# Order of the pending query-head transposes and the first score units in the windowed GQA mixer (layer 1)

A Trainium2 kernel in Tile, reviewed for correctness before it was run.

## The reference

~~~python
import jax, jax.numpy as jnp
from jax import lax
import numpy as np
D_MODEL = 1024
BATCH = 1
SEQ = 256
DEPTH = 2
N_MIXERS = 3
D_HEAD = 64
ROT_DIM = D_HEAD // 4
ROPE_THETA = 500000.0
D_FF = 2816
PLE_DIM = 256
RMS_EPS = 1e-6
NEG_INF = -1e30
N_NORMS = 8
A_PAIRS = ((128, 1), (512, 4), (2048, 16))
A_HEADS = 8
A_BLOCK = 64
B_HEADS = 16
B_KV_HEADS = 4
B_RADIUS = 128
B_BLOCK = 128
C_HEADS = 16
GRID_W = 64
NA_ROWS = 8
NA_COLS = 16
NA_QC = 16
NA_KC = 2 * NA_QC
kernel_name = "hybrid_dilated_swa_natten_macaron"
def rms_norm(x, g):
    x32 = x.astype(jnp.float32)
    y = x32 * lax.rsqrt(jnp.mean(x32 * x32, axis=-1, keepdims=True) + RMS_EPS)
    return (y * g.astype(jnp.float32)).astype(x.dtype)
def swiglu(x, wi, wo):
    gate, up = jnp.split(x @ wi, 2, axis=-1)
    return (jax.nn.silu(gate) * up) @ wo
def rope_tables(seq):
    pos = jnp.arange(seq, dtype=jnp.float32)
    inv = ROPE_THETA ** (-jnp.arange(0, ROT_DIM, 2, dtype=jnp.float32) / ROT_DIM)
    ang = pos[:, None] * inv[None, :]
    return jnp.cos(ang), jnp.sin(ang)
def apply_rope(x, cos, sin):
    shape = (cos.shape[0],) + (1,) * (x.ndim - 3) + (cos.shape[1],)
    c = cos.reshape(shape).astype(x.dtype)
    s = sin.reshape(shape).astype(x.dtype)
    half = ROT_DIM // 2
    x1, x2, rest = x[..., :half], x[..., half:ROT_DIM], x[..., ROT_DIM:]
    return jnp.concatenate([x1 * c - x2 * s, x2 * c + x1 * s, rest], axis=-1)
def band_attention(q, k, v, radius, block, sink=None):
    n, length, hk, grp, dh = q.shape
    nb = -(-length // block)
    pad = nb * block - length
    qb = jnp.pad(q, ((0, 0), (0, pad), (0, 0), (0, 0), (0, 0))).reshape(n, nb, block, hk, grp, dh)
    def three_blocks(a):
        a = jnp.pad(a, ((0, 0), (block, pad + block), (0, 0), (0, 0))).reshape(n, nb + 2, block, hk, dh)
        return jnp.concatenate([a[:, :-2], a[:, 1:-1], a[:, 2:]], axis=2)
    kb, vb = three_blocks(k), three_blocks(v)
    qpos = jnp.arange(nb * block).reshape(nb, block)
    kpos = jnp.arange(nb)[:, None] * block - block + jnp.arange(3 * block)[None, :]
    rel = kpos[:, None, :] - qpos[:, :, None]
    valid = (jnp.abs(rel) <= radius) & (kpos[:, None, :] >= 0) & (kpos[:, None, :] < length)
    s = jnp.einsum('nbqhgd,nbkhd->nbhgqk', qb, kb).astype(jnp.float32) * (dh ** -0.5)
    s = jnp.where(valid[None, :, None, None], s, NEG_INF)
    m = jnp.max(s, axis=-1)
    if sink is not None:
        sk = sink.astype(jnp.float32)[None, None, :, :, None]
        m = jnp.maximum(m, sk)
    pr = jnp.exp(s - m[..., None])
    den = jnp.sum(pr, axis=-1)
    if sink is not None:
        den = den + jnp.exp(sk - m)
    o = jnp.einsum('nbhgqk,nbkhd->nbqhgd', pr.astype(v.dtype), vb)
    o = o / jnp.transpose(den, (0, 1, 4, 2, 3))[..., None]
    lse = jnp.transpose(m + jnp.log(den), (0, 1, 4, 2, 3))
    o = o.reshape(n, nb * block, hk, grp, dh)[:, :length].astype(q.dtype)
    lse = lse.reshape(n, nb * block, hk, grp)[:, :length]
    return o, lse
def dilated_mixer(h, wqkv, wo, cos, sin):
    b, s, _ = h.shape
    ng = len(A_PAIRS)
    qkv = (h @ wqkv).reshape(b, s, 3, ng, A_HEADS, D_HEAD)
    q = apply_rope(qkv[:, :, 0], cos, sin)
    k = apply_rope(qkv[:, :, 1], cos, sin)
    v = qkv[:, :, 2]
    outs, lses = [], []
    for g, (window, dil) in enumerate(A_PAIRS):
        sub = s // dil
        def to_sub(a):
            return a.reshape(b, sub, dil, A_HEADS, D_HEAD).transpose(0, 2, 1, 3, 4).reshape(b * dil, sub, A_HEADS, D_HEAD)
        o, lse = band_attention(to_sub(q[:, :, g])[:, :, :, None], to_sub(k[:, :, g]), to_sub(v[:, :, g]),
                                window // (2 * dil), A_BLOCK)
        o = o[:, :, :, 0].reshape(b, dil, sub, A_HEADS, D_HEAD).transpose(0, 2, 1, 3, 4).reshape(b, s, A_HEADS, D_HEAD)
        lse = lse[..., 0].reshape(b, dil, sub, A_HEADS).transpose(0, 2, 1, 3).reshape(b, s, A_HEADS)
        outs.append(o)
        lses.append(lse)
    wts = jax.nn.softmax(jnp.stack(lses, axis=0), axis=0)
    o = jnp.sum(wts[..., None] * jnp.stack(outs, axis=0).astype(jnp.float32), axis=0).astype(h.dtype)
    return o.reshape(b, s, A_HEADS * D_HEAD) @ wo
def window_gqa_mixer(h, wqkv, wo, sink, cos, sin):
    b, s, _ = h.shape
    grp = B_HEADS // B_KV_HEADS
    qkv = h @ wqkv
    q = qkv[..., :B_HEADS * D_HEAD].reshape(b, s, B_HEADS, D_HEAD)
    k = qkv[..., B_HEADS * D_HEAD:(B_HEADS + B_KV_HEADS) * D_HEAD].reshape(b, s, B_KV_HEADS, D_HEAD)
    v = qkv[..., (B_HEADS + B_KV_HEADS) * D_HEAD:].reshape(b, s, B_KV_HEADS, D_HEAD)
    q = apply_rope(q, cos, sin).reshape(b, s, B_KV_HEADS, grp, D_HEAD)
    k = apply_rope(k, cos, sin)
    o, _ = band_attention(q, k, v, B_RADIUS, B_BLOCK, sink.reshape(B_KV_HEADS, grp))
    return o.reshape(b, s, B_HEADS * D_HEAD) @ wo
def neighbourhood_mixer(h, wqkv, wo, rpb):
    b, s, _ = h.shape
    rows = s // GRID_W
    kh = min(NA_ROWS, rows)
    ncb = GRID_W // NA_QC
    qkv = (h @ wqkv).reshape(b, rows, GRID_W, 3, C_HEADS, D_HEAD)
    q = qkv[:, :, :, 0] * (D_HEAD ** -0.5)
    k, v = qkv[:, :, :, 1], qkv[:, :, :, 2]
    qcol = np.arange(GRID_W).reshape(ncb, NA_QC)
    kstart = np.clip(np.arange(ncb) * NA_QC - NA_COLS // 2, 0, GRID_W - NA_KC)
    kcol = kstart[:, None] + np.arange(NA_KC)[None, :]
    cstart = np.clip(qcol - NA_COLS // 2, 0, GRID_W - NA_COLS)
    col_valid = (kcol[:, None, :] >= cstart[..., None]) & (kcol[:, None, :] < cstart[..., None] + NA_COLS)
    dc_idx = np.clip(kcol[:, None, :] - qcol[:, :, None] + NA_COLS - 1, 0, 2 * NA_COLS - 2)
    kc = k[:, :, kcol]
    vc = v[:, :, kcol]
    def row_fn(r):
        rs = jnp.clip(r - kh // 2, 0, rows - kh)
        kw = lax.dynamic_slice_in_dim(kc, rs, kh, axis=1)
        vw = lax.dynamic_slice_in_dim(vc, rs, kh, axis=1)
        qr = lax.dynamic_index_in_dim(q, r, axis=1, keepdims=False).reshape(b, ncb, NA_QC, C_HEADS, D_HEAD)
        sc = jnp.einsum('bnqhd,bjnchd->bhnqjc', qr, kw).astype(jnp.float32)
        dr_idx = rs + jnp.arange(kh) - r + NA_ROWS - 1
        bias = rpb[:, dr_idx][:, :, dc_idx].transpose(0, 2, 3, 1, 4)
        sc = sc + bias.astype(jnp.float32)[None]
        sc = jnp.where(col_valid[None, None, :, :, None, :], sc, NEG_INF)
        pr = jax.nn.softmax(sc.reshape(b, C_HEADS, ncb, NA_QC, kh * NA_KC), axis=-1)
        pr = pr.reshape(b, C_HEADS, ncb, NA_QC, kh, NA_KC).astype(vw.dtype)
        o = jnp.einsum('bhnqjc,bjnchd->bnqhd', pr, vw)
        return o.reshape(b, GRID_W, C_HEADS * D_HEAD)
    out = lax.map(row_fn, jnp.arange(rows))
    return out.transpose(1, 0, 2, 3).reshape(b, s, C_HEADS * D_HEAD) @ wo
def setup_inputs(seed: int = 0) -> dict:
    key = jax.random.key(seed)
    ks = jax.random.split(key, 16)
    f32 = jnp.float32
    def dense(k, shape, fan_in):
        return jax.random.normal(k, shape, f32) * (fan_in ** -0.5)
    n_a = len(range(0, DEPTH, N_MIXERS))
    n_b = len(range(1, DEPTH, N_MIXERS))
    n_c = len(range(2, DEPTH, N_MIXERS))
    ng = len(A_PAIRS)
    return {
        "x": jax.random.normal(ks[0], (BATCH, SEQ, D_MODEL), f32),
        "p": jax.random.normal(ks[1], (DEPTH, BATCH, SEQ, PLE_DIM), f32),
        "norm_g": 1.0 + 0.02 * jax.random.normal(ks[2], (DEPTH, N_NORMS, D_MODEL), f32),
        "ffn_wi": dense(ks[3], (DEPTH, 2, D_MODEL, 2 * D_FF), D_MODEL),
        "ffn_wo": dense(ks[4], (DEPTH, 2, D_FF, D_MODEL), D_FF),
        "ple_proj": dense(ks[5], (DEPTH, PLE_DIM, D_MODEL), PLE_DIM),
        "ple_gate": dense(ks[6], (DEPTH, D_MODEL, D_MODEL), D_MODEL),
        "a_wqkv": dense(ks[7], (n_a, D_MODEL, 3 * ng * A_HEADS * D_HEAD), D_MODEL),
        "a_wo": dense(ks[8], (n_a, A_HEADS * D_HEAD, D_MODEL), A_HEADS * D_HEAD),
        "b_wqkv": dense(ks[9], (n_b, D_MODEL, (B_HEADS + 2 * B_KV_HEADS) * D_HEAD), D_MODEL),
        "b_wo": dense(ks[10], (n_b, B_HEADS * D_HEAD, D_MODEL), B_HEADS * D_HEAD),
        "b_sink": 0.5 * jax.random.normal(ks[11], (n_b, B_HEADS), f32),
        "c_wqkv": dense(ks[12], (n_c, D_MODEL, 3 * C_HEADS * D_HEAD), D_MODEL),
        "c_wo": dense(ks[13], (n_c, C_HEADS * D_HEAD, D_MODEL), C_HEADS * D_HEAD),
        "c_rpb": 0.1 * jax.random.normal(ks[14], (n_c, C_HEADS, 2 * NA_ROWS - 1, 2 * NA_COLS - 1), f32),
    }
def reference(x, p, norm_g, ffn_wi, ffn_wo, ple_proj, ple_gate, a_wqkv, a_wo,
              b_wqkv, b_wo, b_sink, c_wqkv, c_wo, c_rpb):
    cos, sin = rope_tables(x.shape[1])
    h = x
    for i in range(DEPTH):
        g = norm_g[i]
        h = h + 0.5 * rms_norm(swiglu(rms_norm(h, g[0]), ffn_wi[i, 0], ffn_wo[i, 0]), g[1])
        hn = rms_norm(h, g[2])
        mixer, j = i % N_MIXERS, i // N_MIXERS
        if mixer == 0:
            y = dilated_mixer(hn, a_wqkv[j], a_wo[j], cos, sin)
        elif mixer == 1:
            y = window_gqa_mixer(hn, b_wqkv[j], b_wo[j], b_sink[j], cos, sin)
        else:
            y = neighbourhood_mixer(hn, c_wqkv[j], c_wo[j], c_rpb[j])
        h = h + rms_norm(y, g[3])
        h = h + 0.5 * rms_norm(swiglu(rms_norm(h, g[4]), ffn_wi[i, 1], ffn_wo[i, 1]), g[5])
        e = p[i].astype(h.dtype) @ ple_proj[i]
        gate = jax.nn.sigmoid(rms_norm(h, g[6]) @ ple_gate[i])
        h = h + rms_norm(e * gate, g[7])
    return h
_drawn_inputs = setup_inputs
def setup_inputs(seed=0):
    import zlib
    import numpy as np
    out = dict(_drawn_inputs(seed))
    spreads = {}
    factors = {'b_sink': 8.0}
    for name, (base, spread) in spreads.items():
        noise = np.random.default_rng([zlib.crc32(name.encode()), seed]).standard_normal(out[name].shape)
        drawn = base * np.exp(spread * noise) if base else spread * noise
        out[name] = __import__('jax').numpy.asarray(drawn.astype(out[name].dtype))
    for name, factor in factors.items():
        out[name] = (out[name] * factor).astype(out[name].dtype)
    return out
~~~

## The kernel before

This version read memory that it had not written, or went out of bounds:

~~~text
RuntimeError: Attempt to read data for sbuf tensor m4t_6732 (id: 1053) accessed memory that's potentially conflicting with
  - m4t_2490 (line 45, id: 367)
~~~

~~~python
from contextlib import ExitStack
import concourse.bass as bass
import concourse.tile as tile
from concourse import mybir
from concourse.masks import make_identity
from concourse._compat import with_exitstack
F32 = mybir.dt.float32
F32R = mybir.dt.float32r
I32 = mybir.dt.int32
AF = mybir.ActivationFunctionType
ALU = mybir.AluOpType
P = 128
D = 1024
KT = D // P
DFF = 2816
NJ = DFF // 256
DH = 64
EPS = 1e-6
LO = 512
WARM = 9
PASSES = ((0, 0), (0, 1), (1, 0))
@with_exitstack
def trunk_kernel(ctx, tc, x, p, norm_g, ffn_wi, ffn_wo, ple_proj, ple_gate, a_wqkv, a_wo,
                 b_wqkv, b_wo, b_sink, rope, mask_a, mask_b, out):
    nc = tc.nc
    pool = lambda name, bufs, **kw: ctx.enter_context(tc.tile_pool(name=name, bufs=bufs, **kw))
    const = pool("const", 1)
    stat = pool("stat", 8)
    raws = pool("raws", 4)
    wts = pool("wts", 9)
    hgs = pool("hgs", 1)
    m4 = pool("m4", 11)
    w2 = pool("w2", 12)
    ps_y = pool("ps_y", 4, space=bass.MemoryType.PSUM)
    ps_a = pool("ps_a", 2, space=bass.MemoryType.PSUM)
    ps_t = pool("ps_t", 2, space=bass.MemoryType.PSUM)
    ident = const.tile([P, P], F32, name="ident")
    make_identity(nc, ident)
    h = [const.tile([P, D], F32, name=f"h{t}") for t in range(2)]
    def small():
        return stat.tile([P, 1], F32, name="small", tag="small", bufs=40)
    def w2_tile(shape, dt=F32):
        return w2.tile(shape, dt, name="w2t", tag="w2t")
    def m4_tile(shape, dt=F32):
        return m4.tile(shape, dt, name="m4t", tag="m4t")
    def bank(which, shape=(P, 512)):
        pl = {"y": ps_y, "a": ps_a, "t": ps_t}[which]
        return pl.tile(list(shape), F32, name=f"ps{which}", tag=f"ps{which}")
    def split(dst_hi, dst_lo, src):
        nc.scalar.copy(dst_hi, src)
        nc.vector.tensor_tensor(dst_lo, src, dst_hi.bitcast(F32), ALU.subtract)
    def weight(loads, later=False):
        raw = raws.tile([P, 1024], F32, name="raw", tag="raw")
        w = wts.tile([P, 2, 1024], F32R, name="w", tag="w")
        for dst, src in loads:
            nc.sync.dma_start(dst(raw), src)
        def halves():
            for i in range(0, 1024, 512):
                split(w[:, 0, i:i + 512], w[:, 1, i:i + 512], raw[:, i:i + 512])
            return w
        if later:
            return halves
        nc.scalar.copy(w[:, 0, :], raw)
        for i in range(0, 1024, LO):
            nc.vector.tensor_tensor(w[:, 1, i:i + LO], raw[:, i:i + LO], w[:, 0, i:i + LO].bitcast(F32), ALU.subtract)
        return w
    def weight_kt2(src, c, cols, later=False):
        n = len(cols)
        wd = 512 // n
        v = src[c * 256:(c + 1) * 256, :].rearrange("(kt p) f -> p kt f", p=P)
        return weight([
            (lambda r, i=i: r.rearrange("p (kt f) -> p kt f", kt=2)[:, :, i * wd:(i + 1) * wd],
             v[:, :, c0:c0 + wd]) for i, c0 in enumerate(cols)], later)
    def weight_rows(src, k):
        return weight([(lambda r: r, src[k * P:(k + 1) * P, :])])
    def inv_rms(parts, factor):
        k = 256.0 / (3.0 * factor)
        accs = []
        for a in parts:
            junk = w2_tile([P, 512])
            s = small()
            nc.scalar.activation(junk, a, AF.Square, scale=k / 32.0, accum_out=s)
            accs.append(s)
        v, z0, t0, z1, t1, q, r = [small() for _ in range(7)]
        ts = nc.gpsimd.tensor_scalar
        ts(v, accs[0], accs[1], EPS * k * k, ALU.add, ALU.add)
        ts(z0.bitcast(I32), v.bitcast(I32), -0.5, 1597463007.0 - 2.0 ** 31, ALU.mult, ALU.add)
        ts(t0, z0, z0, v, ALU.mult, ALU.mult)
        ts(z1, t0, -3.0, z0, ALU.add, ALU.mult)
        ts(t1, z1, z1, v, ALU.mult, ALU.mult)
        ts(q, t1, -40.0 / 3.0, t1, ALU.add, ALU.mult)
        ts(r, q, 80.0, z1, ALU.add, ALU.mult)
        return r
    def load_g(row):
        gb = const.tile([P, D], F32, name="gb", tag="gb", bufs=2)
        nc.sync.dma_start(gb, norm_g[row // 8, row % 8:row % 8 + 1, :].partition_broadcast(P))
        return gb
    class Act:
        def __init__(self, t, row):
            self.t, self.row, self.T, self._rstd = t, row, None, None
        def fin(self):
            if self.T is not None:
                return
            t = self.t
            self.T = hgs.tile([P, 2, D], F32R, name=f"hgT{t}", tag=f"hgT{t}")
            hgs_ = []
            for q in range(2):
                pt = bank("t")
                for k in range(4):
                    kk = 4 * q + k
                    nc.tensor.transpose(pt[:, k * P:(k + 1) * P], h[t][:, kk * P:(kk + 1) * P], ident)
                hg = w2_tile([P, 4, P])
                nc.vector.tensor_tensor(hg, pt.rearrange("p (k q) -> p k q", k=4),
                                        gcol[:, 4 * q:4 * q + 4, self.row].unsqueeze(2).broadcast_to([P, 4, P]), ALU.mult)
                hgs_.append(hg)
            for q, hg in enumerate(hgs_):
                qs = slice(q * 512, (q + 1) * 512)
                split(self.T[:, 0, qs], self.T[:, 1, qs], hg.rearrange("p k q -> p (k q)"))
        @property
        def rstd(self):
            if self._rstd is None:
                hh = h[self.t]
                self._rstd = inv_rms([hh[:, 0:512], hh[:, 512:1024]], 1.0)
            return self._rstd
    def boundary(t, y, gb, factor, row):
        yg = []
        for i in range(2):
            g = w2_tile([P, 512])
            nc.vector.tensor_tensor(g, y[i], gb[:, i * 512:(i + 1) * 512], ALU.mult)
            yg.append(g)
        r = inv_rms(y, factor)
        for i in range(2):
            s = slice(i * 512, (i + 1) * 512)
            nc.vector.scalar_tensor_tensor(h[t][:, s], yg[i], r, h[t][:, s], ALU.mult, ALU.add)
        if row is not None:
            return Act(t, row)
    def lhs(a, hl, k):
        return a.T[:, hl, k * P:(k + 1) * P]
    def nothing():
        pass
    def proj(ps, a, ws, mid=nothing, part=range(4), hi_first=False):
        a.fin()
        if hi_first:
            order = [(kk, 0) for kk in range(8)] + [(kk, n) for kk in range(8) for n in (1, 2)]
            for i, (kk, n) in enumerate(order):
                xh, wh = PASSES[n]
                nc.tensor.matmul(ps, lhs(a, xh, kk), ws[kk // 2][:, wh, (kk % 2) * 512:(kk % 2 + 1) * 512],
                                 start=(i == 0), stop=(i == 23))
            return
        for c in part:
            for k in range(2):
                for n, (xh, wh) in enumerate(PASSES):
                    nc.tensor.matmul(ps, lhs(a, xh, 2 * c + k), ws[c][:, wh, k * 512:(k + 1) * 512],
                                     start=(c == 0 and k == 0 and n == 0), stop=(c == 3 and k == 1 and n == 2))
            if c == 1:
                mid()
    def rowprods(y, lhsf, ws, first=True, last=True, tail=2, after=None):
        n = len(ws)
        tail = min(tail, n) if last else 0
        def one(k, half):
            for i, (xh, wh) in enumerate(PASSES):
                nc.tensor.matmul(y[half], lhsf(k, xh), ws[k][:, wh, half * 512:(half + 1) * 512],
                                 start=(first and k == 0 and i == 0), stop=(last and k == n - 1 and i == 2))
        for k in range(n - tail):
            for half in range(2):
                one(k, half)
            if after:
                after(k)
        for half in range(2):
            for k in range(n - tail, n):
                one(k, half)
    def ffn(acts, wi, wo, g_row, row, nxt, first=None):
        w1, w2s, sus, uT, y, fps = {}, {}, {}, {}, {}, {}
        if first:
            w1[0] = first[0]
        def f1(t, j, mid=nothing, part=range(4)):
            if j not in w1:
                w1[j] = [weight_kt2(wi, c, (j * 256, DFF + j * 256)) for c in range(4)]
            if 0 in part:
                fps[t] = bank("a")
            ps = fps[t]
            proj(ps, acts[t], w1[j], mid, part, first is not None and t == 0 and j == 0)
            if 3 not in part:
                return
            su = w2_tile([P, 2, 256])
            nc.scalar.activation(su[:, 0, :], ps[:, 0:256], AF.Silu, scale=acts[t].rstd)
            nc.vector.scalar_tensor_tensor(su[:, 1, :], ps[:, 256:512], acts[t].rstd, su[:, 0, :],
                                           ALU.mult, ALU.mult)
            sus[t, j] = su
        def tr(t, j):
            su = sus.pop((t, j))
            pt = bank("t")
            for f in range(2):
                nc.tensor.transpose(pt[:, f * P:(f + 1) * P], su[:, 1, f * P:(f + 1) * P], ident)
            u = w2_tile([P, 2, 256], F32R)
            split(u[:, 0, :], u[:, 1, :], pt[:, 0:256])
            uT[t, j] = u
        def f2(t, j):
            if j not in w2s:
                w2s[j] = [weight_rows(wo, 2 * j + f) for f in range(2)]
            if j == 0:
                y[t] = [bank("y") for _ in range(2)]
            u = uT.pop((t, j))
            rowprods(y[t], lambda f, hl: u[:, hl, f * P:(f + 1) * P], w2s[j], j == 0, j == NJ - 1)
        f1(0, 0)
        f1(0, 1, acts[1].fin)
        if first:
            first[1].close()
        tr(0, 0)
        f1(1, 0)
        tr(0, 1)
        f2(0, 0)
        f1(1, 1)
        tr(1, 0)
        f2(1, 0)
        for j in range(2, NJ - 1):
            f1(0, j)
            tr(1, j - 1)
            f1(1, j)
            tr(0, j)
            f2(0, j - 1)
            f2(1, j - 1)
            if j == 2:
                gb = load_g(g_row)
                if first:
                    load_tokens([rp[:, t, :] for t in range(2)], rope)
        j = NJ - 1
        f1(0, j)
        tr(1, j - 1)
        f2(0, j - 1)
        tr(0, j)
        f1(1, j, part=(0, 1))
        f2(0, j)
        a0 = boundary(0, y[0], gb, 0.5, row)
        f1(1, j, part=(2, 3))
        f2(1, j - 1)
        nxt()
        tr(1, j)
        a0.fin()
        f2(1, j)
        a1 = boundary(1, y[1], gb, 0.5, row)
        return [a0, a1]
    rp = const.tile([P, 2, 32], F32, name="rp")
    def rope_(q, t, nh):
        v = q.rearrange("p (h d) -> p h d", d=DH)
        rt = w2_tile([P, 2, 8, 16])
        cc = rp[:, t, 0:16].unsqueeze(1).broadcast_to([P, nh, 16])
        sn = rp[:, t, 16:24].unsqueeze(1).broadcast_to([P, nh, 8])
        sp = rp[:, t, 24:32].unsqueeze(1).broadcast_to([P, nh, 8])
        a, b = rt[:, 0, 0:nh, :], rt[:, 1, 0:nh, :]
        nc.vector.tensor_tensor(b[:, :, 0:8], v[:, :, 8:16], sn, ALU.mult)
        nc.vector.tensor_tensor(b[:, :, 8:16], v[:, :, 0:8], sp, ALU.mult)
        nc.vector.tensor_tensor(a, v[:, :, 0:16], cc, ALU.mult)
        nc.vector.tensor_tensor(v[:, :, 0:16], a, b, ALU.add)
    def neg_scaled(a):
        r = small()
        nc.vector.tensor_scalar(r, a.rstd, -0.125, None, ALU.mult)
        return r
    def heads_T(src, dst, t, n):
        pt = bank("t")
        for i in range(n):
            nc.tensor.transpose(pt[:, i * P:(i + 1) * P], src[:, i * P:(i + 1) * P], ident)
        nc.scalar.copy(dst, pt[:, 0:n * P].rearrange("p (n q) -> p n q", n=n))
    def pv_out(o_ps, oT, slot):
        split(oT[:, 0, slot, :], oT[:, 1, slot, :], o_ps[:, 0:P])
    def transpose_p(sm_of, kts):
        pt = bank("t")
        for i, a in enumerate(kts):
            nc.tensor.transpose(pt[:, i * P:(i + 1) * P], sm_of(a), ident)
        pT = w2_tile([P, 4, P])
        nc.scalar.copy(pT, pt.rearrange("p (n q) -> p n q", n=4))
        return pT
    def out_proj(t, oTs, ws, y):
        rowprods(y, lambda k, hl: oTs[k // 4][:, hl, k % 4, :], ws)
    def mixer_a(acts, gb, row):
        msk = const.tile([P, 2, 512], F32, name="msk", tag="msk")
        nc.sync.dma_start(msk, mask_a.rearrange("(t p) k -> p t k", p=P))
        ns = {}
        def nscale(t):
            if t not in ns:
                ns[t] = neg_scaled(acts[t])
            return ns[t]
        V = {}
        qT, kT = {}, {}
        pend = []
        def flush():
            while pend:
                pend.pop()()
        def block(kind, g):
            ws = [weight_kt2(a_wqkv[0], c, ((kind * 3 + g) * 512,)) for c in range(4)]
            if kind == 2:
                dst = V[g] = m4_tile([P, 2, 512])
            else:
                dst = (qT, kT)[kind][g] = m4_tile([P, 4, 256])
            def one(t, mid=flush):
                ps = bank("a")
                proj(ps, acts[t], ws, mid)
                if kind == 2:
                    nc.scalar.activation(dst[:, t, :], ps, AF.Copy, scale=acts[t].rstd)
                    return
                q = w2_tile([P, 512])
                nc.scalar.activation(q, ps, AF.Copy, scale=nscale(t) if kind == 0 else acts[t].rstd)
                rope_(q, t, 8)
                pend.append(lambda: heads_T(q, dst[:, :, t * P:(t + 1) * P], t, 4))
            return one
        def scores(t, hd):
            rows = slice(64 * (hd % 2), 64 * (hd % 2) + 64)
            pr = hd // 2
            s = bank("y")
            qs = slice(t * P, (t + 1) * P)
            for g, (c0, ks) in enumerate(((0, slice(0, 256)), (256, qs), (384, qs))):
                n = ks.stop - ks.start
                nc.tensor.matmul(s[:, c0:c0 + n], qT[g][rows, pr, qs], kT[g][rows, pr, ks], start=True, stop=True)
            sm = w2_tile([P, 512])
            mn, den, rd = small(), small(), small()
            nc.vector.tensor_tensor_reduce(sm, s, msk[:, t, :], 1.0, 3e38, ALU.add, ALU.min, accum_out=mn)
            nc.scalar.activation(sm, sm, AF.Exp, scale=-1.0, bias=mn, accum_out=den)
            nc.vector.reciprocal(rd, den)
            nc.vector.tensor_scalar(sm, sm, rd, None, ALU.mult)
            return sm
        oT, o_ps = {}, {}
        pTs = {}
        def trans(t, hd):
            sm = sms.pop((t, hd))
            pTs[t, hd] = transpose_p(lambda i: sm[:, i * P:(i + 1) * P], range(4))
        def values(t, hd):
            pT = pTs.pop((t, hd))
            if hd % 2 == 0:
                o_ps[t] = bank("a")
            rows = slice(64 * (hd % 2), 64 * (hd % 2) + 64)
            for i, (g, kt) in enumerate(((0, 0), (0, 1), (1, t), (2, t))):
                nc.tensor.matmul(o_ps[t][rows, 0:P], V[g][:, kt, hd * DH:(hd + 1) * DH], pT[:, i, :],
                                 start=(i == 0), stop=(i == 3))
            if hd == 0:
                oT[t] = m4_tile([P, 2, 4, P], F32R)
            if hd % 2 == 1:
                pv_out(o_ps[t], oT[t], hd // 2)
        b0 = block(2, 0)
        b0(0)
        b1 = block(2, 1)
        b1(0, acts[1].fin)
        b0(1)
        b1(1)
        for g in range(3):
            for kind in range(2):
                b = block(kind, g)
                b(0)
                b(1)
        b = block(2, 2)
        b(0)
        sms = {}
        units = [(t, hd) for t in range(2) for hd in range(8)]
        def score(n):
            if n < len(units):
                sms[units[n]] = scores(*units[n])
        b(1, lambda: [score(n) for n in range(2)])
        return attend(units, score, trans, values, 2,
                      [lambda k=k: weight_rows(a_wo[0], k) for k in range(4)],
                      lambda t: [oT[t]], gb, row)
    def attend(units, score, trans, values, done, wload, oTs, gb, row, flush=nothing):
        ahead = 4
        for n in range(done, ahead):
            score(n)
        trans(*units[0])
        res, ws = [], []
        def finish(t):
            if not ws:
                ws.extend(f() for f in wload)
            y = [bank("y") for _ in range(2)]
            out_proj(t, oTs(t), ws, y)
            res.append(boundary(t, y, gb, 1.0, row))
        for n, u in enumerate(units):
            score(n + ahead)
            if n == 1:
                flush()
            if n + 1 < len(units):
                trans(*units[n + 1])
            values(*u)
            if n == 8:
                finish(0)
        res[0].fin()
        finish(1)
        return res
    def mixer_b(acts, gb, row):
        msk = const.tile([P, 2, 512], F32, name="msk", tag="msk")
        nc.sync.dma_start(msk[:, :, 0:256], mask_b.rearrange("(t p) k -> p t k", p=P))
        nsk = const.tile([P, 16], F32, name="nsk")
        nc.sync.dma_start(nsk, b_sink[0:1, :].partition_broadcast(P))
        nc.vector.tensor_scalar(nsk, nsk, -1.0, None, ALU.mult)
        ns = {}
        def nscale(t):
            if t not in ns:
                ns[t] = neg_scaled(acts[t])
            return ns[t]
        V = m4_tile([P, 2, 256])
        kT = m4_tile([P, 2, 256])
        qT = [m4_tile([P, 4, 256]) for _ in range(2)]
        pend = []
        def flush():
            while pend:
                pend.pop()()
        def kv_block():
            ws = [weight_kt2(b_wqkv[0], c, (1024,)) for c in range(4)]
            def one(t, mid=flush):
                ps = bank("a")
                proj(ps, acts[t], ws, mid)
                k = w2_tile([P, 512])
                nc.scalar.activation(k[:, 0:256], ps[:, 0:256], AF.Copy, scale=acts[t].rstd)
                nc.scalar.activation(V[:, t, :], ps[:, 256:512], AF.Copy, scale=acts[t].rstd)
                rope_(k[:, 0:256], t, 4)
                pend.append(lambda: heads_T(k, kT[:, :, t * P:(t + 1) * P], t, 2))
            return one
        def q_block(a):
            ws = [weight_kt2(b_wqkv[0], c, (a * 512,)) for c in range(4)]
            def one(t, mid=flush):
                ps = bank("a")
                proj(ps, acts[t], ws, mid)
                q = w2_tile([P, 512])
                nc.scalar.activation(q.rearrange("p (i u d) -> p u i d", u=2, d=DH),
                                     ps.rearrange("p (u i d) -> p u i d", u=2, d=DH),
                                     AF.Copy, scale=nscale(t))
                rope_(q, t, 8)
                pend.append(lambda: heads_T(q, qT[a][:, :, t * P:(t + 1) * P], t, 4))
            return one
        def scores(t, un):
            a, ih, u = un // 4, un // 2 % 2, un % 2
            s = bank("y")
            sm = w2_tile([P, 2, 257])
            mn = stat.tile([P, 2], F32, name="pair", tag="pair", bufs=12)
            den = stat.tile([P, 2], F32, name="pair", tag="pair", bufs=12)
            rd = stat.tile([P, 2], F32, name="pair", tag="pair", bufs=12)
            rows = slice(64 * u, 64 * u + 64)
            hd0 = 8 * a + 4 * u + 2 * ih
            for i in range(2):
                nc.tensor.matmul(s[:, i * 256:(i + 1) * 256], qT[a][rows, 2 * ih + i, t * P:(t + 1) * P],
                                 kT[rows, a, :], start=True, stop=True)
            nc.vector.tensor_copy(sm[:, :, 256], nsk[:, hd0:hd0 + 2])
            for i in range(2):
                nc.vector.tensor_tensor_reduce(sm[:, i, 0:256], s[:, i * 256:(i + 1) * 256], msk[:, t, 0:256], 1.0,
                                               nsk[:, hd0 + i:hd0 + i + 1], ALU.add, ALU.min,
                                               accum_out=mn[:, i:i + 1])
                nc.scalar.activation(sm[:, i, :], sm[:, i, :], AF.Exp, scale=-1.0, bias=mn[:, i:i + 1],
                                     accum_out=den[:, i:i + 1])
            nc.vector.reciprocal(rd, den)
            for i in range(2):
                nc.vector.tensor_scalar(sm[:, i, 0:256], sm[:, i, 0:256], rd[:, i:i + 1], None, ALU.mult)
            return sm
        oT, o_ps = {}, {}
        pTs = {}
        def trans(t, un):
            sm = sms.pop((t, un))
            pTs[t, un] = transpose_p(lambda n: sm[:, n // 2, (n % 2) * P:(n % 2 + 1) * P], range(4))
        def values(t, un):
            a, ih, u = un // 4, un // 2 % 2, un % 2
            pT = pTs.pop((t, un))
            if u == 0:
                o_ps[t] = bank("a")
            kv = 2 * a + u
            for i in range(2):
                for kt in range(2):
                    nc.tensor.matmul(o_ps[t][64 * u:64 * u + 64, i * P:(i + 1) * P], V[:, kt, kv * DH:(kv + 1) * DH],
                                     pT[:, 2 * i + kt, :], start=(kt == 0), stop=(kt == 1))
            if un % 4 == 0:
                oT[t, a] = m4_tile([P, 2, 4, P], F32R)
            if u == 1:
                o = oT[t, a]
                split(o[:, 0, 2 * ih:2 * ih + 2, :].rearrange("p n q -> p (n q)"),
                      o[:, 1, 2 * ih:2 * ih + 2, :].rearrange("p n q -> p (n q)"), o_ps[t][:, 0:256])
        def wo_pair(k):
            a, i = divmod(k, 4)
            r0 = (8 * a + i) * DH
            return weight([(lambda r, u=u: r[64 * u:64 * u + 64, :], b_wo[0, r0 + 256 * u:r0 + 256 * u + 64, :])
                           for u in range(2)])
        b0 = kv_block()
        b0(0)
        b1 = q_block(0)
        b1(0, acts[1].fin)
        b0(1)
        b1(1)
        b = q_block(1)
        b(0)
        units = [(t, un) for t in range(2) for un in range(8)]
        sms = {}
        def score(n):
            if n < len(units):
                sms[units[n]] = scores(*units[n])
        b(1, lambda: [score(n) for n in range(2)])
        return attend(units, score, trans, values, 2, [lambda k=k: wo_pair(k) for k in range(8)],
                      lambda t: [oT[t, 0], oT[t, 1]], gb, row, flush)
    def emb_load(layer):
        pin = w2_tile([P, 2, 256])
        load_tokens([pin[:, t, :] for t in range(2)], p[layer, 0])
        def prep():
            pt = bank("t")
            for k in range(2):
                for t in range(2):
                    c0 = k * 256 + t * P
                    nc.tensor.transpose(pt[:, c0:c0 + P], pin[:, t, k * P:(k + 1) * P], ident)
            pT = m4_tile([P, 2, 512], F32R)
            split(pT[:, 0, :], pT[:, 1, :], pt)
            return pT
        return prep
    def emb(layer, pT):
        ws = [weight_rows(ple_proj[layer], k) for k in range(2)]
        e = []
        for t in range(2):
            et = m4_tile([P, D])
            for i in range(2):
                ps = bank("a")
                for k in range(2):
                    for n, (xh, wh) in enumerate(PASSES):
                        nc.tensor.matmul(ps, pT[:, xh, k * 256 + t * P:k * 256 + (t + 1) * P],
                                         ws[k][:, wh, i * 512:(i + 1) * 512],
                                         start=(k == 0 and n == 0), stop=(k == 1 and n == 2))
                nc.scalar.activation(et[:, i * 512:(i + 1) * 512], ps, AF.Copy, scale=0.5)
            e.append(et)
        return e
    def ple(acts, e, layer, gb, row):
        ws, res = [], []
        for t in range(2):
            acts[t].fin()
            if not ws:
                ws = [weight_rows(ple_gate[layer], k) for k in range(8)]
            z = [bank("y") for _ in range(2)]
            if t == 0:
                rowprods(z, lambda k, hl: lhs(acts[0], hl, k), ws,
                         after=lambda k: acts[1].fin() if k == 5 else None)
            else:
                rowprods(z, lambda k, hl: lhs(acts[1], hl, k), ws, tail=2 if row is not None else 8,
                         after=lambda k: res[0].fin() if k == 5 and row is not None else None)
            r = small()
            nc.vector.tensor_scalar(r, acts[t].rstd, 0.5, None, ALU.mult)
            vs = []
            for i in range(2):
                s = slice(i * 512, (i + 1) * 512)
                th = w2_tile([P, 512])
                nc.scalar.activation(th, z[i], AF.Tanh, scale=r)
                nc.vector.scalar_tensor_tensor(e[t][:, s], th, 1.0, e[t][:, s], ALU.add, ALU.mult)
                vs.append(e[t][:, s])
            res.append(boundary(t, vs, gb, 1.0, row))
            if row is None:
                store_tokens(t)
        return res
    def load_tokens(dsts, src):
        v = src.rearrange("(m r) d -> r m d", r=4)
        for t in range(2):
            for s in range(2):
                nc.sync.dma_start(dsts[t][64 * s:64 * s + 64, :], v[2 * t + s])
    def store_tokens(t):
        v = out[0].rearrange("(m r) d -> r m d", r=4)
        for i in range(2):
            for s in range(2):
                c = slice(i * 512, (i + 1) * 512)
                nc.sync.dma_start(v[2 * t + s][:, c], h[t][64 * s:64 * s + 64, c])
    v = x[0].rearrange("(m r) d -> r m d", r=4)
    gall = m4_tile([16, D])
    nc.sync.dma_start(gall, norm_g.rearrange("l n d -> (l n) d"))
    for i in range(2):
        for r in range(2):
            nc.sync.dma_start(h[0][64 * r:64 * r + 64, i * 512:(i + 1) * 512], v[r][:, i * 512:(i + 1) * 512])
    first = [weight_kt2(ffn_wi[0, 0], c, (0, DFF), later=True) for c in range(4)]
    for r in range(2):
        nc.sync.dma_start(h[1][64 * r:64 * r + 64, :], v[2 + r])
    gcol = const.tile([P, KT, 16], F32, name="gcol")
    acts = [Act(t, 0) for t in range(2)]
    E = mybir.EngineType
    start = ExitStack()
    start.enter_context(tc.manual_schedule(engines={E.PE}))
    with tc.manual_schedule(engines={E.DVE, E.Activation}):
        warm = small()
        nc.vector.memset(warm, 0.0)
        nc.scalar.activation(warm, warm, AF.Silu)
        pw = bank("a")
        for i in range(WARM):
            nc.tensor.matmul(pw[:, 0:P], ident, ident, start=True, stop=True)
        pt = bank("t")
        for k in range(KT):
            nc.tensor.transpose(pt[:, 16 * k:16 * k + 16], gall[:, k * P:(k + 1) * P], ident[0:16, 0:16])
        nc.vector.tensor_copy(gcol.rearrange("p k n -> p (k n)"), pt[:, 0:16 * KT])
        acts[0].fin()
        first = [f() for f in first]
        acts[0].rstd
    for layer in range(2):
        b = 8 * layer
        acts = ffn(acts, ffn_wi[layer, 0], ffn_wo[layer, 0], b + 1, b + 2, nothing, None if layer else (first, start))
        acts = (mixer_a if layer == 0 else mixer_b)(acts, load_g(b + 3), b + 4)
        box = []
        prep = emb_load(layer)
        acts = ffn(acts, ffn_wi[layer, 1], ffn_wo[layer, 1], b + 5, b + 6,
                   lambda: box.append(emb(layer, prep())))
        acts = ple(acts, box[0], layer, load_g(b + 7), b + 8 if layer == 0 else None)
_INS = ['x', 'p', 'norm_g', 'ffn_wi', 'ffn_wo', 'ple_proj', 'ple_gate', 'a_wqkv', 'a_wo', 'b_wqkv', 'b_wo', 'b_sink']
_OUT = (1, 256, 1024)
def _tables():
    import numpy as np
    n = 256
    pos = np.arange(n, dtype=np.float32)
    inv = np.float32(500000.0) ** (-np.arange(0, 16, 2, dtype=np.float32) / np.float32(16))
    ang = pos[:, None] * inv[None, :].astype(np.float32)
    c, s = np.cos(ang).astype(np.float32), np.sin(ang).astype(np.float32)
    rope = np.concatenate([c, c, -s, s], axis=1)
    order = np.concatenate([np.arange(r, n, 4) for r in range(4)])
    rel = order[None, :] - order[:, None]
    big = np.float32(1e30)
    zero = np.float32(0.0)
    own = np.stack([np.arange(128) + 128 * (i // 128) for i in range(n)])
    orel = np.take_along_axis(rel, own, axis=1)
    ma = np.concatenate([
        np.where(np.abs(rel) <= 64, zero, big),
        np.where((orel % 4 == 0) & (np.abs(orel) <= 256), zero, big),
        np.where((orel % 16 == 0) & (np.abs(orel) <= 1024), zero, big)], axis=1).astype(np.float32)
    mb = np.where(np.abs(rel) <= 128, zero, big).astype(np.float32)
    return {"rope": rope, "mask_a": ma, "mask_b": mb}
def kernel(**inputs):
    import numpy as _np
    import concourse.bacc as _bacc
    import concourse.tile as _tile
    from concourse.bass_utils import run_bass_kernel_spmd as _run
    nc = _bacc.Bacc("TRN2", target_bir_lowering=False, num_devices=1)
    arrays, args = {}, []
    for name, a in [(n, inputs[n]) for n in _INS] + list(_tables().items()):
        a = _np.ascontiguousarray(a)
        arrays[f"in_{name}_dram"] = a
        args.append(nc.dram_tensor(f"in_{name}_dram", a.shape, mybir.dt.from_np(a.dtype), kind="ExternalInput").ap())
    args.append(nc.dram_tensor("out_dram", _OUT, F32, kind="ExternalOutput").ap())
    with _tile.TileContext(nc) as tc:
        trunk_kernel(tc, *args)
    r = _run(nc, [arrays], core_ids=[0])
    return r.results[0]["out_dram"]
~~~

## The change

The windowed mixer delays the transpose of each projected query or key block, so that TensorE runs it inside the next projection while RoPE finishes. The change gives the last query projection a `mid` step that first drains the pending transposes and then issues score units 0 and 1. The left half of `qT[1]` is then in place before any unit of the second query block is scored, while four score units still run ahead of the value products. The right half is still drained inside `attend`.

~~~diff
--- before.py
+++ after.py
@@ -483,9 +483,13 @@
         sms = {}
         def score(n):
             if n < len(units):
                 sms[units[n]] = scores(*units[n])
-        b(1, lambda: [score(n) for n in range(2)])
+        def mid():
+            flush()
+            for n in range(2):
+                score(n)
+        b(1, mid)
         return attend(units, score, trans, values, 2, [lambda k=k: wo_pair(k) for k in range(8)],
                       lambda t: [oT[t, 0], oT[t, 1]], gb, row, flush)
     def emb_load(layer):
         pin = w2_tile([P, 2, 256])
~~~

## The check

The check is the build for the chip, then a run in the instruction-level simulator with its race detector on. The run must end, and the outputs must be finite and agree with the reference within bounds. The ways it can end:

A. it passes
B. a data race: two accesses to the same memory (SBUF, PSUM or DRAM) that nothing orders, a PSUM bank conflict among them
C. a semaphore race: a wait that different increments can meet, or an increment or clear that is not ordered with a wait and can change what the wait sees
D. deadlock or hang: instructions wait on each other for ever, whether the build finds the cycle, the simulator stops, or the run times out
E. NaN or inf turns up in an output or on the way
F. wrong values: finite, but they differ from the reference by more than the check allows
G. a read of memory that was never written or still holds another tile's data, or an access out of bounds
H. the build refuses the kernel: no space, an operand or instruction that the hardware rules do not allow, or a check of the builder such as low-precision accumulation
I. the chip stops the program with an error

## The review, before the run

**The reported read.** In `mixer_b`, `pend` evolves as follows.
- `b0(0)` leaves k/t0, and `b1(0, acts[1].fin)` adds q0/t0.
- `b0(1)` drains both and leaves k/t1.
- `b1(1)` drains that and leaves q0/t1.
- `b(0)` drains that and leaves q1/t0.

Before the change, `b(1, lambda: ...)` drained nothing. With `ahead = 4`, `attend` calls `score(4)` at n=0. Unit 4 has `a = un // 4 = 1`, so it reads `qT[1][..., 0:128]`. The first drain came at `if n == 1`, after `score(5)`, so `qT[1]` was read before any write.

The message fits. Counting SBUF tiles in creation order puts `qT[1]` at about the 1050th, and the last `kT` of layer 0 close to the 367th. No other m4 tile of layer 1 is read ahead of its write.

**After the change.** `mid()` drains q1/t0, whose `heads_T` writes all four slots of columns 0:128, and then scores units 0 and 1. Those use `qT[0]` t0 and both halves of `kT[:, 0, :]`, all drained by then. `b(1)` leaves only q1/t1.
- Units 2 and 3 need `qT[0]` only.
- Units 4 to 7 need `qT[1]` columns 0:128, now written.
- Units 8 to 11 need `qT[0]` t1, drained in `b(0)`.
- Units 12 to 15 need `qT[1]` columns 128:256. The first is `score(12)` at n=8, well after the drain at n=1.

That late drain writes columns 128:256 while t0 scores read 0:128, so the bytes are disjoint.

**mixer_a under the same lookahead.** Its last pending item, k of g=2 for t1, is drained in `b(0)` of `block(2, 2)`. V blocks add nothing to `pend`. It is safe.

**Slots.**
- m4 has 11. `mixer_b` holds V, kT, two qT and four oT, which makes 8.
- w2 has 12. At the start of `attend` the live tiles are q1/t1, at most six `sm` and two or three pT, about 10. The earlier drain frees q1/t0 sooner than before.
- `pair` has 12 at three per unit, freed inside the unit.
- wts has 9, and `wo_pair` holds 8.

Code order fits every tag, so no slot cycle appears. SBUF size is unchanged.

**PSUM.** `mid` falls inside an open accumulation in an `a` bank. The transposes go to a `t` bank and the scores to `y` banks, so no start flag clears the open group. In `values`, the two column groups of a half are finished one after the other. u=1 lies in partitions 64–127, which are other quadrants; as the Trainium skill's PSUM page states, a first matmul clears bits per bank and quadrant. At n=8, `finish(0)` takes two `y` banks after the score banks have been read.

**Layouts past the old stopping point.**
- `q` is rearranged to (i u d), so slot i holds head 8a+i in rows 0:64 and 8a+4+i in rows 64:128.
- `kT[rows, a]` holds kv head 2a+u, and `V` uses `kv = 2 * a + u`.
- The sink index `8 * a + 4 * u + 2 * ih` matches.
- `wo_pair` loads rows (8a+i)·64 and 256 rows further, matching oT slot i.

**Softmax.** Scores are negated by `neg_scaled`. The min starts from the negated sink, and column 256 is filled by `tensor_copy` before Exp. `den` therefore includes the sink, and only columns 0:256 are normalised.

**Final layer.** With `row=None`, `tail=8` leaves the `after` hook uncalled, so `res[0].fin()` on None is never reached. `store_tokens` uses the same permutation as the load.

**Numerics.** The hi/lo three-pass products stay close to fp32. The rsqrt seed is negative and the first step makes it positive, so `r` equals factor/rms.

**Least trusted.** The part of layer 1 after `score(4)` deserves the least trust: `values`, `wo_pair` and the last `ple`. The old run may never have executed it, but every shape and index there checks out.

A 0.91, B 0.01, C 0.01, D 0.02, E 0.005, F 0.02, G 0.02, H 0.004, I 0.001.
Forecast: A.

## The result

The version passed the check.

## Why

**What the earlier run decides.** The tool refused a read of `m4t_6732` (id 1053) whose bytes conflicted with `m4t_2490` (id 367). The ids differ by 686. If only SBUF tiles are counted, in creation order, the code puts `qT[1]` of layer 1 686 tiles after the last `kT` of layer 0:
- 4 for the rest of that key block
- 9 for the last V block
- 119 for the units, output projection and boundaries of layer 0
- 239 for the second feed-forward with the embedding
- 77 for `ple`
- 231 for the first feed-forward of layer 1
- 7 from `load_g` to `qT[1]`

So the refused tile is `qT[1]`, and its slot still held that key tile.

**Why it was unwritten.** `b(0)` left q1/t0 in `pend`. The old `b(1, lambda: [score(n) for n in range(2)])` replaced the default `mid=flush`, so nothing was drained there. `attend` then ran `score(n + ahead)`, which is unit 4 at n=0. Unit 4 has `a = un // 4` equal to 1 and reads columns 0:128 of `qT[1]`. The first drain, under `if n == 1:`, came after units 4 and 5 had been scored.

Dependencies are recorded in code order. A read that precedes every write of its tile has no producer to wait for.

**What orders it now.** `mid` calls `flush()` inside the last projection. `heads_T(q, qT[a][:, :, t * P:(t + 1) * P], t, 4)` then writes columns 0:128 in all four slots, ahead of every unit with a=1. From there Tile orders the copy before the score matmuls.

**The half that stays late.** q1/t1 is appended only after `mid`, so it is still drained at n=1. Its first reader is unit 12, scored at n=8. The t0 units read columns 0:128 while this drain writes 128:256. A drain moved to n=8 or later (`score(n + ahead)` comes before the drain in the loop body), or a lookahead of 11 or more with the drain at n=1, would put the read first again (not run).

**The other operands.** `kT` and `qT[0]` are complete by the end of `b(0)`. `b0(1)` drains k/t0 and q0/t0, `b1(1)` drains k/t1, and `b(0)` drains q0/t1. Swapping the drain and the two scores inside `mid` would therefore still put none of these reads before its write (not run); the drain of q1/t0 has to precede unit 4.

**PSUM and slots.** The drain falls inside an open accumulation in an `a` bank, but the transposes take a `t` bank and the scores `y` banks. A transpose placed in the `a` bank could have cleared the accumulation state of the open group. The mixer holds 8 of 11 `m4` slots, and the new order frees q1/t0 earlier.

**What is not settled.** The pass does not separate the later parts of layer 1; they are shown correct only as a whole, within the bounds of the check. How close the result came to those bounds, and what the earlier drain costs in time, is not shown.

## On a chip

No run on a chip is shown. The simulator pass leaves open how closely the chip's `Exp`, `Tanh` and `Silu` follow the simulated ones; the Trainium skill's page "ScalarE: Activation LUTs" says they are table approximations with a per-function error budget. It also leaves open whether the chip rounds the `F32R` halves of `split` as the simulator does, on which nothing shown decides.

## The review in hindsight

The deciding step was listing the contents of `pend` after every projection and then setting the first reader of each half of `qT[1]` against its drain: unit 4 after the new `mid`, unit 12 well after n=1. That explains the old refusal and shows that the late second drain is harmless.

The tile count was given only as "about the 1050th" and "close to the 367th". The difference between the two ids can be counted exactly, at 686, without knowing where the numbering starts. That would have turned "The message fits" into an identification of both tiles.

The bound "at most six `sm`" is loose, since in code order at most four scored units are waiting for their transposes, but it errs on the safe side.

## What to carry to other kernels

When work is deferred in a list and drained by a default callback, check every call that replaces the callback: the next drain, inside the replacement or after it, must precede the first reader in code order. With a lookahead, take the first reader from the issue index (`n + ahead`), not from the unit being consumed. Go through the halves of a tile separately, since each may have its own drain and its own first reader. When a tool names two tile ids, count the tiles between them in the code to learn which tiles they are.
